# A change to a kernel

A Trainium2 kernel in raw Bass. Each change is traced through the code before it is run; then its result is given, and at the end why.

## The inputs

From the reference program:

~~~python
D_MODEL = 1024
BATCH = 1
SEQ = 128
DEPTH = 2
DEC_BATCH = 1
DEC_SEQ = 512
PAST_LEN = 128
GRID_W = 64
HEAD_DIM = 64
A_HEADS = 8
A_KV_HEADS = 2
B_HEADS = 8
NA_ROWS = 8
NA_COLS = 16
Q_BLOCK = 128
ROPE_THETA = 10000.0
D_INNER = 2 * D_MODEL
SSD_HEAD_DIM = 64
SSD_HEADS = D_INNER // SSD_HEAD_DIM
SSD_GROUPS = 4
SSD_STATE = 128
SSD_CONV = 5
SSD_CHUNK = 128
D_FF = 2816
N_MOD = 9
N_ATTN_LAYERS = (DEPTH + 1) // 2
N_SSD_LAYERS = DEPTH // 2
EPS = 1e-6
A_Q = A_HEADS * HEAD_DIM
A_KV = A_KV_HEADS * HEAD_DIM
B_W = B_HEADS * HEAD_DIM
ATTN_IN = A_Q + 2 * A_KV + 3 * B_W
ATTN_OUT = A_Q + B_W
SSD_BC = SSD_GROUPS * SSD_STATE
SSD_CONV_DIM = D_INNER + 2 * SSD_BC
SSD_IN = D_INNER + SSD_CONV_DIM + 2 * SSD_HEADS
kernel_name = "hybrid_flow_gqa_natten_ssd_macaron"
~~~

The reference program's inputs, by name, type and shape:

~~~text
x_prompt: float32 [1, 128, 1024]
x_sample: float32 [1, 512, 1024]
cache_attn_k: float32 [1, 1, 128, 2, 64]
cache_attn_v: float32 [1, 1, 128, 2, 64]
cache_na_k: float32 [1, 1, 128, 8, 64]
cache_na_v: float32 [1, 1, 128, 8, 64]
state_ssd_fwd: float32 [1, 1, 32, 64, 128]
state_ssd_bwd: float32 [1, 1, 32, 64, 128]
c: float32 [1, 1024]
c_ctx: float32 [1024]
w_mod: float32 [2, 1024, 9216]
b_mod: float32 [2, 9216]
norm_pre: float32 [2, 3, 1024]
norm_post: float32 [2, 3, 1024]
ffn_w_gate: float32 [2, 2, 1024, 2816]
ffn_w_up: float32 [2, 2, 1024, 2816]
ffn_w_down: float32 [2, 2, 2816, 1024]
attn_w_in: float32 [1, 1024, 2304]
attn_w_out: float32 [1, 1024, 1024]
attn_q_norm: float32 [1, 64]
attn_k_norm: float32 [1, 64]
na_rpb: float32 [1, 8, 15, 31]
ssd_w_in: float32 [1, 1024, 5184]
ssd_conv_w: float32 [1, 5, 3072]
ssd_conv_b: float32 [1, 3072]
ssd_dt_bias: float32 [1, 64]
ssd_a_log: float32 [1, 2, 32]
ssd_d: float32 [1, 32]
ssd_norm: float32 [1, 2048]
ssd_w_out: float32 [1, 2048, 1024]
~~~

## The kernel

This version passes the check below. Parts that the changes do not touch are left out, as marked.

~~~python
import concourse.bass as bass
from concourse import mybir
from contextlib import ExitStack
import numpy as np
F32 = mybir.dt.float32
F32R = mybir.dt.float32r
ACT = mybir.ActivationFunctionType
ALU = mybir.AluOpType
AXX = mybir.AxisListType.X
D = 1024
KD = D // 128
CTX, LAT = 128, 512
T = CTX + LAT
# ... lines 14 to 34 left out
class Phase:
    def __init__(self, name, s, N, nk, role, w, w0=0, freer="dve"):
        self.name, self.s, self.N, self.nk, self.role = name, s, N, nk, role
# ... lines 38 to 41 left out
def phases_of(s):
# ... lines 43 to 48 left out
    if s == 1:
        return [Phase("ain", s, 18, KD, "F", "ain"), Phase("aout", s, KD, KD, "L", "aout")]
# ... lines 51 to 54 left out
def units_of(phases):
    units = []
    for p in phases:
        p.u0 = len(units)
# ... lines 59 to 68 left out
        p.u1 = len(units)
    at, freed, tenant, events = 0, {"dve": 0, "act": 0}, {}, 0
    held = None
    for i, u in enumerate(units):
# ... lines 73 to 77 left out
        u.before = [tenant[b] for b in u.banks if b in tenant]
        for b in u.banks:
            tenant[b] = u
        if u.p.name in ("guA", "guB"):
            if u.n % 2 == 0:
                held = u
            else:
                freed["dve"] += 2 * len(u.hs)
                held.freed = u.freed = freed["dve"]
                held.event = u.event = events
                u.gate = held
                events += 1
        else:
            freed[u.p.freer] += len(u.hs)
            u.freed = freed[u.p.freer]
    return units
class Steps:
    def __init__(self, eng, sem):
        self.eng, self.sem, self.n = eng, sem, 0
    def __call__(self, ins):
        ins.then_inc(self.sem, 1)
        self.n += 1
    def wait(self):
        self.eng.wait_ge(self.sem, self.n)
GROUPS, GH = 4, 8
LATE = (4, 3, 2)
PREPASS = [(j, g) for g in range(GROUPS) for j in LATE]
ITEMS = [(j, g) for j in range(BLK) for g in range(GROUPS)]
STATES = [(j, g, 1) for j, g in PREPASS] + [(j, g, w) for j, g in ITEMS for w in ((0, 1) if j == 0 else (0,) if j < BLK - 1 else ())]
class Job:
    def __init__(self, i, kind, t, b):
        self.i, self.kind, self.t, self.b = i, kind, t, b
        na = kind in ("nc", "nl")
        self.tq, self.tk, self.to = (6 + t, 10 + t, 4 + t) if na else (t, 4, t)
        self.n = {"gc": CTX, "nc": CTX, "gl": T, "nl": 2 * WIN + CTX}[kind]
        self.tiles = [(h, j) for h in range(2) for j in range(self.n // 128)]
        self.groups = [self.tiles[q:q + 4] for q in range(0, len(self.tiles), 4)]
# ... lines 115 to 120 stand in the diff
        kinds += [("nc", t, 0)] + [("nl", t, b) for b in range(4)]
    jobs = [Job(i, *k) for i, k in enumerate(kinds)]
    n, tenant = 0, {}
    for job in jobs:
        job.g0 = n
        job.before = []
        for q in range(len(job.groups)):
            job.before.append(tenant.get(q))
            tenant[q] = n
            n += 1
        job.g1 = n
    return jobs
def build(nc, d, subs):
    phases = [p for s in subs for p in phases_of(s)]
    units = units_of(phases)
    by_name = {(p.name, p.s): p for p in phases}
    last_sub = subs[-1]
    def units_in(p):
        return units[p.u0:p.u1]
    h_event = {(u.p.name[2], u.p.s, u.n // 2, h): u.event
               for u in units if u.p.name in ("guA", "guB") for h in u.hs}
    mod_at, t = {}, FIRST_MODS
    for u in units:
        if not u.place[0] and u.p.name in ("guA", "guB", "dnA") and u.u > FIRST:
            mod_at[u.u] = list(range(t, min(2 * MT, t + (2 if u.p.name == "dnA" and u.p.s == 0 else 1))))
            t += len(mod_at[u.u])
    jobs = attention_jobs()
    z_units = [u for u in units if u.p.name in ("sz", "szB")]
    ctx = ExitStack()
    with ctx:
        def sb(name, shape, dt=F32):
            return ctx.enter_context(nc.sbuf_tensor(name, shape, dt))
        def sem(name):
            return ctx.enter_context(nc.semaphore(name))
        x = sb("x", [128, KD, T])
        M0 = (nc.sbuf_base + 31) // 32 * 32
        xh = sb("xh", [128, KD, T], F32R)
        xl = sb("xl", [128, KD, T], F32R)
# ... lines 159 to 186 left out
        ident, hones, rotm = cst[:, 0:128], cst[:, 128:256], cst[:, 256:384]
        pt = at("pt", [128, 18, T], 0)
# ... lines 189 to 192 left out
        vb = at("vb", [128, 512], 57856)
        vn = at("vn", [128, 8, 512], 59904)
# ... lines 195 to 234 left out
        third = (by_name["soutA", 4].u0 + 2) % SPLITS
# ... lines 236 to 254 left out
        P = ctx.enter_context(nc.psum_tensor("P", [128, 8, 512], F32))
# ... lines 256 to 272 left out
        lo_done = sem("lo_done")
        unit_done = sem("unit_done")
        freed = {"dve": sem("freed_dve"), "act": sem("freed_act")}
# ... lines 276 to 306 left out
        kv_out = sem("kv_out")
# ... lines 308 to 311 left out
        hq_norm = sem("hq_norm")
# ... lines 313 to 315 left out
        v_tr = sem("v_tr")
        v_cp = sem("v_cp")
# ... lines 318 to 320 left out
        p_done = sem("p_done")
        pn_done = sem("pn_done")
        tr_done = sem("tr_done")
        ptr_done = sem("ptr_done")
        pv_done = sem("pv_done")
        o_hi = sem("o_hi")
        o_done = sem("o_done")
# ... lines 328 to 393 left out
        def flat(s):
            return P[:, 2 * s:2 * s + 2, :].rearrange("p b c -> p (b c)")
# ... lines 396 to 410 left out
        def queries(ap, job):
            t0 = CTX + 128 * job.b if job.kind in ("gl", "nl") else 0
            return ap[:, t0:t0 + 128]
        PRE, POST = 0, 1
# ... lines 415 to 439 left out
        SIDES = (((0, 0, CTX), (1, CTX, C)), ((1, C, T),))
# ... lines 441 to 444 left out
        WHOLE = ((0, 0, CTX), (1, CTX, T))
# ... lines 446 to 449 left out
        def _(sp):
# ... lines 451 to 457 left out
            def load_unit(u):
                if u.u >= 2:
                    sp.wait_ge(lo_done, u.u - 1)
                sp.dma_start(raw[:, u.u % 2, 0:u.p.nk * 128], d[u.p.w][u.p.w0 + u.n]).then_inc(arrived[u.u % 2], 16)
            def load_first(k):
# ... lines 463 to 466 left out
                dst = mraw[:, :, :].rearrange("p a b -> p (a b)") if k == 6 else wfirst[:, k % 7, :]
                sp.dma_start(dst, d["wfirst"][k]).then_inc(first_in[k], 16)
# ... lines 469 to 477 left out
            for dst, src in ((bmod[:, :, :], d["bmod"]), (npre[:, :, :, :], d["npre"]),
                             (npost[:, :, :, :], d["npost"]), (cst[:, :], d["cst"])):
                sp.dma_start(dst, src).then_inc(in_sem, 16)
# ... lines 481 to 485 left out
            def attention_inputs(p):
                sp.wait_ge(unit_done, p.u0)
                for dst, src in ((gqk[:, :], d["gqk"]), (kc[:, :, :], d["kc"]),
                                 (vc[:, :], d["vc"]), (trig[:, :, :], d["trig"])):
                    sp.dma_start(dst, src).then_inc(attn_in, 16)
            def ssd_inputs(p):
                sp.wait_ge(unit_done, p.u0)
                sp.wait_ge(mod_mac, made(2 * MT))
                for dst, src in ((tri[:, :, :], d["tri"]), (cw[:, :, :], d["cw"]), (svec[:, :], d["svec"]), (scst[:, :], d["scst"])):
                    sp.dma_start(dst, src).then_inc(ssd_in, 16)
            def ssd_states(p):
                sp.wait_ge(unit_done, p.u0)
                sp.dma_start(sbw[:, 3, :], d["s0"][1]).then_inc(st_in, 16)
                sp.dma_start(sf[:, :], d["s0"][0]).then_inc(st_in, 16)
                sp.wait_ge(lo_done, p.u0 + 2)
# ... lines 501 to 513 left out
            for u in units:
                p = u.p
                if p.name == "aout" and u.u == p.u0 + 6:
                    sp.wait_ge(unit_done, p.u0 + 1)
                    load_conditions()
                if p.name == "soutA" and u.u == p.u0 + 2:
# ... lines 520 to 524 left out
                if p.name == "ain" and u.u == p.u0 + 8:
                    attention_inputs(p)
                if p.name == "sz" and u.u == p.u0 + 2:
# ... lines 528 to 539 left out
            sp.wait_ge(kv_out, 32)
            sp.wait_ge(out_sem, 16 * (1 + KD // 2))
        @block.gpsimd
        def _(pool):
# ... lines 544 to 551 left out
            def blocks(j, t):
                n = 2 * j + t
                if n == 0:
                    pool.wait_ge(rows_done, 2)
                    pool.wait_ge(unit_done, by_name["soutA", 4].u0)
# ... lines 557 to 618 left out
            for u in units:
# ... lines 620 to 626 left out
                if u.p.name == "sx" and u.u == u.p.u1 - 1:
                    scan()
        @block.scalar
        def _(act):
            def high(u):
# ... lines 632 to 634 left out
                n = u.p.nk * 128
                nc.scalar.copy(wh[:, u.u % SPLITS, 0:n], raw[:, u.u % 2, 0:n]).then_inc(hi_done, 1)
            def square(kind, s, h, k):
# ... lines 638 to 649 left out
                src = x if kind == PRE else ft
                nc.scalar.square(sq_slot(h, k), half(src[:, k, :], h)).then_inc(sq_done[h], 1)
# ... lines 652 to 661 left out
            def first_copy(k):
# ... lines 663 to 665 left out
                nc.scalar.copy(first_rows[:, k % 2, :], P[:, 6 + k % 2, 0:256]).then_inc(first_cp, 1)
            def first_shifted(k):
                for h in range(2):
                    act.wait_ge(t_done[h], k + 1)
                for c, t0, t1 in WHOLE:
                    nc.scalar.activation(xh[:, k, t0:t1], ft[:, k, t0:t1], ACT.Identity, bias=mod[:, k, c:c + 1]).then_inc(xh_done[c], 1)
# ... lines 672 to 682 left out
            def quad_copy(s, h):
                act.wait_ge(quad_sum[h], s)
                nc.scalar.copy(sq_slot(h, 1), norm_total(PRE, s, h)).then_inc(quad_cp[h], 1)
# ... lines 686 to 697 left out
            def shifted(s, h, k):
                act.wait_ge(t_done[h], KD * s + k + 1)
                for c, t0, t1 in SIDES[h]:
                    ins = nc.scalar.activation(xh[:, k, t0:t1], ft[:, k, t0:t1], ACT.Identity, bias=mod[:, SHIFT[s] + k, c:c + 1])
                ins.then_inc(xh_done[h], 1)
            def post_square(s, h, u, k):
                act.wait_ge(freed["dve"], u.freed)
                square(POST, s, h, k)
            def window0(s, i, last):
                if i:
                    post_square(s, 1, units[by_name[last].u0 + KD + i - 1], i - 1)
                else:
                    if s != 1:
                        nc.scalar.preload_act_table_set(LOG_EXP)
                    post_square(s, 0, units[by_name[last].u0 + KD - 1], KD - 1)
# ... lines 713 to 723 left out
            def window1(s, i, last):
                if i == 0:
                    post_square(s - 1, 1, units[by_name[last].u1 - 1], KD - 1)
# ... lines 727 to 737 left out
            def head_square(k):
                act.wait_ge(freed["dve"], units[by_name["ain", 1].u0 + AHEAD + k].freed)
                if k >= 2:
                    act.wait_ge(hq_sum, k - 1)
                nc.scalar.square(sqb[:, k % 2, :], pt[:, k, :]).then_inc(hq_sq, 1)
            def head_root(k):
                r = rsb[:, k % 2, :]
                act.wait_ge(hq_sum, k + 1)
                if k >= 2:
                    act.wait_ge(hq_norm, k - 1)
                nc.scalar.activation(two(r), P[:, 6:8, 0:C], ACT.Ln, bias=eps[:, 0:1], scale=1.0 / HD).then_inc(hq_log, 1)
                act.wait_ge(hq_log, k + 1)
                nc.scalar.activation(r, r, ACT.Exp, scale=-0.5).then_inc(hq_root, 1)
            def prepare(i):
                if i == 0:
                    head_square(0)
                if i < 5:
                    head_root(i)
                    if i < 4:
                        head_square(i + 1)
            def load_bias(t):
                act.dma_start(tb[t % 2][:, :], d["bias"][t]).then_inc(tb_in[t % 2], 16)
            def exps(job):
                i, q = job.i, job.i % 4
                if i >= 2:
                    act.wait_ge(tr_done, jobs[i - 2].g1)
                for h in range(2):
                    act.wait_ge(nm_done, maxima(job, h))
                    nc.scalar.activation(pb[:, i % 2, h, 0:job.n], score(job)[:, h, :], ACT.Exp, bias=st[:, 1, q, h:h + 1],
                                         scale=1.0 if job.kind[0] == "n" else HD ** -0.5,
                                         accum_out=st[:, 2, q, h:h + 1]).then_inc(p_done, 1)
            def shares(job):
                i, q = job.i, job.i % 4
                act.wait_ge(rc_done, i - 15)
                for h in range(2):
                    p = pb[:, i % 2, h, 0:job.n]
                    nc.scalar.activation(p, p, ACT.Copy, scale=st[:, 3, q, h:h + 1]).then_inc(pn_done, 1)
            def turn(job):
                i = job.i
                if i >= 2:
                    act.wait_ge(pv_done, i - 1)
                for q, group in enumerate(job.groups):
# ... lines 780 to 798 stand in the diff
                    if i < len(jobs):
# ... lines 800 to 807 stand in the diff
                if n == 20:
                    for i in range(4):
                        act.wait_ge(z_out[i], 16 * len(z_units[i::4]))
                act.wait_ge(conv_done, q + 3)
                nc.scalar.activation(xs[:, n, 0:CTX], cv[:, b, 0:CTX], ACT.Silu)
                nc.scalar.activation(xs[:, n, CTX:T], cv[:, b, CTX + 4:T + 4], ACT.Silu).then_inc(xs_done, 1)
            def decays(m):
                A = nc.scalar.activation
                if m == 0:
                    nc.scalar.preload_act_table_set(LOG_EXP)
                    act.wait_ge(sp_dve, 1)
                    A(ex[0:64, :], neg[0:64, :], ACT.Exp).then_inc(sp_act, 1)
                    act.wait_ge(sp_dve, 2)
                    A(sp_ln[0:64, :], up[0:64, :], ACT.Ln).then_inc(sp_act, 1)
                    act.wait_ge(ssd_in, 64)
                    A(arow, arow, ACT.Exp).then_inc(sp_act, 1)
                    nc.scalar.copy(identr, ident)
                    nc.scalar.copy(tmaskr, tmask)
                if m == 2:
                    act.wait_ge(dt_floor, 1)
                    A(lndt[:, :, :], lndt[:, :, :], ACT.Ln).then_inc(ln_done, 1)
                if m == 3:
                    act.wait_ge(dec_sum, 1)
                    A(wdt[:, :, :, :], P[:, 6, 0:320].rearrange("p (w j h) -> p w j h", w=2, j=BLK), ACT.Exp).then_inc(dec_exp, 1)
                    A(cd[:, :, :], P[:, 7, 0:320].rearrange("p (j h) -> p j h", j=BLK), ACT.Exp).then_inc(dec_exp, 1)
                if m == 4:
                    act.wait_ge(dec_sum, 2)
                    A(ec[:, :, :, :], P[:, 6, 0:320].rearrange("p (w j h) -> p w j h", w=2, j=BLK), ACT.Exp).then_inc(dec_exp, 1)
                if m in (5, 6):
                    act.wait_ge(rows_sum, m - 4)
                    if m == 6:
                        act.wait_ge(rows_done, 1)
                    nc.scalar.copy(hi_rows.bitcast(F32R), flat(3)[:, 0:T]).then_inc(rows_hi, 1)
            def scan():
                A = nc.scalar.activation
                act.wait_ge(xs_done, XT + BCT + 2)
                for g in range(GROUPS):
# ... lines 845 to 847 left out
                    nc.scalar.copy(btok[:, 0:128 * len(LATE)], P[:, 5, 0:128 * len(LATE)]).then_inc(b_cp, 1)
                def tokens_of(j):
                    act.wait_ge(b_tr, GROUPS + j + 1)
                    act.wait_ge(s_sum, sum(1 for x in STATES[len(PREPASS):] if x[0] < j) + len(PREPASS))
                    nc.scalar.copy(btok[:, :], P[:, 7, :]).then_inc(b_cp, 1)
# ... lines 853 to 866 left out
                for i in range(-1, len(ITEMS)):
                    nxt = i + 1
                    if nxt < len(ITEMS):
# ... lines 870 to 873 left out
                        nc.scalar.copy(xtok[:, nxt % 2, :], P[:, 2, :]).then_inc(x_cp, 1)
# ... lines 875 to 883 left out
                def high_y(f):
                    act.wait_ge(y_done, GROUPS * (BLK - 1) + f // 4 + 1)
                    act.wait_ge(off_done, len(ITEMS) - GROUPS)
                    nc.scalar.copy((xh if f < KD else yh)[:, f % KD, :], xs[:, f, :]).then_inc(y_high, 1)
# ... lines 888 to 912 left out
            for u in units:
# ... lines 914 to 919 left out
                if where == "L0" and i:
                    post_square(s, 0, units[p.u0 + i - 1], i - 1)
# ... lines 922 to 929 left out
                if s == 2 and p.name == "guA" and u.u == p.u0 + 2 * AHEAD:
# ... lines 931 to 938 left out
                elif p.name == "sx":
                    q, n = u.u - p.u0, u.n
# ... lines 941 to 943 left out
                    nc.scalar.copy(pad[:, b, 2:2 + CTX], acc(u)[:, 0, 0:CTX])
                    nc.scalar.copy(pad[:, b, CTX + 6:C + 6], acc(u)[:, 0, CTX:C])
                    nc.scalar.copy(pad[:, b, C + 6:T + 6], acc(u)[:, 1, :]).then_inc(pad_done, 1)
                    if q:
                        convolved(units[u.u - 1])
                    if u.u == p.u1 - 1:
                        convolved(u)
                elif p.name in ("sz", "szB"):
# ... lines 952 to 959 left out
                    nc.scalar.activation(z, acc(u), ACT.Silu).then_inc(freed["act"], len(u.hs))
                    act.wait_ge(freed["act"], u.freed)
# ... lines 962 to 965 left out
                if p.name == "sx" and u.u == p.u0:
                    decays(6)
                if p.name == "ain" and u.u == p.u1 - 1:
                    attention(p)
                if p.name == "sx" and u.u == p.u1 - 1:
# ... lines 971 to 975 left out
        def _(dve):
# ... lines 977 to 980 left out
            def low(u):
                dve.wait_ge(arrived[u.u % 2], 16 * (u.u // 2 + 1))
                dve.wait_ge(hi_done, u.u + 1)
                n = u.p.nk * 128
                V.tensor_tensor(wl[:, u.u % SPLITS, 0:n], raw[:, u.u % 2, 0:n],
                                wh[:, u.u % SPLITS, 0:n].bitcast(F32), ALU.subtract).then_inc(lo_done, 1)
# ... lines 987 to 1016 left out
            def lows(s, h, k):
                dve.wait_ge(xh_done[h], KD * s + k + 1)
                for c, t0, t1 in SIDES[h]:
                    ins = V.scalar_tensor_tensor(xl[:, k, t0:t1], ft[:, k, t0:t1], mod[:, SHIFT[s] + k, c:c + 1],
                                                 xh[:, k, t0:t1].bitcast(F32), ALU.add, ALU.subtract)
# ... lines 1022 to 1048 left out
            def mod_tile(t):
# ... lines 1050 to 1052 left out
                w, products = mraw[:, t % 2, :], nbuf[:, 0:D]
                for c in range(2):
                    if t == FIRST_MODS:
                        dve.wait_ge(silu_c, 4)
                    V.scalar_tensor_tensor(products if c == 0 else w, w, 1.0, sc[c][:, :], ALU.mult, ALU.mult,
                                           accum_out=mod[:, t, c:c + 1]).then_inc(mod_mac, 1)
            def head_norm(k):
                dve.wait_ge(attn_in, 16 * 4)
                dve.wait_ge(hq_root, k + 1)
                V.scalar_tensor_tensor(pt[:, k, :], pt[:, k, :], gqk[:, k // 4:k // 4 + 1], rsb[:, k % 2, :],
                                       ALU.mult, ALU.mult).then_inc(hq_norm, 1)
            def rope(k):
                dve.wait_ge(rot_done, k + 1)
                dve.wait_ge(hq_norm, k + 1)
                V.tensor_tensor(turned[:, :], P[:, 6, :], trig[:, 1, :], ALU.mult).then_inc(at_free, 1)
                me(V.tensor_tensor(pt[:, k, CTX:T], pt[:, k, CTX:T], trig[:, 0, :], ALU.mult))
                me.wait()
                dve.wait_ge(at_free, k + 1)
                V.tensor_tensor(pt[:, k, CTX:T], pt[:, k, CTX:T], turned[:, :], ALU.add).then_inc(roped, 1)
                dve.wait_ge(roped, k + 1)
            def prepare(i):
# ... lines 1074 to 1077 left out
                if i == 6:
                    dve.wait_ge(va_tr, 1)
                    V.tensor_copy(vt[:, :, :], flat(3)[:, 0:T].rearrange("p (b c) -> p b c", b=BLK)).then_inc(at_free, 1)
            def bias(job):
# ... lines 1082 to 1085 left out
                me(V.tensor_tensor(score(job)[:, :, 0:2 * WIN], score(job)[:, :, 0:2 * WIN], table, ALU.add))
# ... lines 1087 to 1102 left out
            def shares(job):
                i, q = job.i, job.i % 4
                dve.wait_ge(p_done, 2 * i + 2)
# ... lines 1106 to 1114 left out
            def take(job):
                i = job.i
                o = P[:, out_bank(job), 0:128]
                if job.kind == "nl":
                    o = o.rearrange("p (c r) -> p r c", r=8)
                    hi, lo = [grid(m[:, job.to, CTX:T])[:, :, 16 * job.b:16 * job.b + 16] for m in (xh, xl)]
                else:
                    hi, lo = [queries(m[:, job.to, :], job) for m in (xh, xl)]
                dve.wait_ge(pv_done, i + 1)
                V.tensor_copy(hi, o).then_inc(o_hi, 1)
                dve.wait_ge(o_hi, i + 1)
                V.tensor_tensor(lo, o, hi.bitcast(F32), ALU.subtract).then_inc(o_done, 1)
            def attention(p):
                for i in range(len(jobs) + 2):
                    if 1 <= i <= len(jobs):
                        shares(jobs[i - 1])
                    if i < len(jobs):
                        front(jobs[i])
                    if i >= 2:
                        take(jobs[i - 2])
                    if i + 1 < len(jobs) and jobs[i + 1].kind == "nl":
                        bias(jobs[i + 1])
                dve.wait_ge(kv_out, 32)
            def decays(m):
                if m == 0:
                    v, mx, e, u = dtr[0:64, :], sp_max[0:64, :], ex[0:64, :], up[0:64, :]
                    ng, ln = neg[0:64, :], sp_ln[0:64, :]
                    dve.wait_ge(freed["dve"], units[by_name["sdt", 4].u0].freed)
# ... lines 1143 to 1174 left out
                if m == 3:
                    dve.wait_ge(ln_done, 1)
                    for src, dst in ((da, cols_a), (lndt, cols_d)):
                        rows = dst.rearrange("p j (g w k h) -> p j g w k h", g=GROUPS, w=2, k=4)
                        heads = src[:, :, :].rearrange("p j (w g h) -> p j w g h", w=2, g=GROUPS)
                        for w in range(2):
                            for k in range(4):
                                if src is da or k >= 2:
                                    ins = V.tensor_scalar(rows[:, :, :, w, k, :], heads[:, :, w, :, :],
                                                          -1.0 if src is da and k >= 2 else 1.0, None, ALU.mult)
# ... lines 1185 to 1189 left out
                if m in (5, 6):
                    t = m - 5
                    rows, hi = rk_rows[:, t, :], hi_rows
                    dve.wait_ge(rows_hi, t + 1)
                    me(V.tensor_scalar(rows, flat(3)[:, 0:T], kmask[:, 0:1], None, ALU.mult))
                    me.wait()
                    me(V.scalar_tensor_tensor(rows, hi, kmask[:, 1:2], rows, ALU.mult, ALU.add))
# ... lines 1197 to 1200 left out
            def scan():
                heads = lambda ap: ap.rearrange("p (h q) -> p h q", h=GH)
                def weighted(n, src):
# ... lines 1204 to 1206 left out
                    V.tensor_tensor(heads(xw[:, n % 2, :]), heads(src), bc_last(wdt[:, w, j, GH * g:GH * g + GH], HD),
                                    ALU.mult).then_inc(xw_done, 1)
                def take(n):
# ... lines 1210 to 1219 left out
                    if w == 0:
                        src = dst = sf[:, cols]
                        bank = 7
                    else:
                        src, dst = sbw[:, j - 1, cols], sbw[:, j - 2, cols]
# ... lines 1225 to 1228 left out
                    else:
                        me(V.tensor_tensor(heads(dst), heads(src), decay, ALU.mult))
                        me.wait()
                    V.tensor_tensor(dst, dst, P[:, bank, :], ALU.add).then_inc(s_done, 1)
                dve.wait_ge(lo_done, by_name["soutA", 4].u0 + 2)
# ... lines 1234 to 1242 left out
                def products(i, hf):
                    j, g = ITEMS[i]
                    dve.wait_ge(em_add, 2 * i + hf + 1)
                    dve.wait_ge(cb_done, j + 1)
                    m = em[:, i % 2, 512 * hf:512 * hf + 512].rearrange("p (h l) -> p h l", h=4)
                    V.tensor_tensor(m, m, bc_mid(P[:, 3, 128 * g:128 * g + 128], 4), ALU.mult).then_inc(m_done, 1)
# ... lines 1249 to 1265 left out
                def low_y(f):
                    h, l = (xh, xl) if f < KD else (yh, yl)
# ... lines 1268 to 1272 left out
                for i in range(-1, len(ITEMS)):
# ... lines 1274 to 1276 left out
                    if nxt < len(ITEMS):
# ... lines 1278 to 1289 left out
                        products(nxt, 0)
# ... lines 1291 to 1296 left out
                        products(nxt, 1)
# ... lines 1298 to 1340 left out
            def first_lows(k):
                for h in range(2):
                    dve.wait_ge(xh_done[h], k + 1)
                for c, t0, t1 in WHOLE:
                    V.scalar_tensor_tensor(xl[:, k, t0:t1], ft[:, k, t0:t1], mod[:, k, c:c + 1],
                                           xh[:, k, t0:t1].bitcast(F32), ALU.add, ALU.subtract).then_inc(xn_ready[c], 1)
            def with_bias(lo, n):
                dve.wait_ge(mod_mac, made(lo + n))
                me(V.tensor_tensor(mod[:, lo:lo + n, :], mod[:, lo:lo + n, :], bmod[:, lo:lo + n, :], ALU.add))
# ... lines 1350 to 1371 left out
            for u in units:
# ... lines 1373 to 1389 left out
                if p.name == "sx" and u.u == p.u0:
# ... lines 1391 to 1397 left out
                if p.name in ("guA", "guB"):
                    if n % 2:
# ... lines 1400 to 1403 left out
                        t, hi, lo = tokens(ht[:, :], u), tokens(hh[:, m, :], u), tokens(hl[:, m, :], u)
                        V.tensor_tensor(t, acc(u), tokens(sg[:, e % 2, :], u), ALU.mult).then_inc(freed["dve"], 2 * len(u.hs))
                        dve.wait_ge(freed["dve"], u.freed)
                        V.tensor_copy(hi, t).then_inc(hh_done, 1)
                        dve.wait_ge(hh_done, e + 1)
                        V.tensor_tensor(lo, t, hi.bitcast(F32), ALU.subtract).then_inc(h_ready, 1)
                elif p.name == "ain":
                    if n < 6:
                        ins = V.tensor_copy(tokens(pt[:, n, :], u), acc(u))
                    else:
                        factor = HD ** -0.5 if n < 10 else 1.0
                        turned_grid = grid_columns(pt[:, n, CTX:T])
                        if u.hs[0] == 0:
                            V.tensor_scalar(pt[:, n, 0:CTX], P[:, u.banks[0], 0:CTX], factor, None, ALU.mult)
                            ins = V.tensor_scalar(turned_grid[:, 0:3, :], grid(P[:, u.banks[0], CTX:C]), factor, None, ALU.mult)
                        if u.hs[-1] == 1:
                            ins = V.tensor_scalar(turned_grid[:, 3:8, :], grid(P[:, u.banks[-1], 0:C]), factor, None, ALU.mult)
                    ins.then_inc(freed["dve"], len(u.hs))
                elif p.name in ("dnA", "aout", "soutA"):
                    V.tensor_copy(tokens(ft[:, n, :], u), acc(u)).then_inc(freed["dve"], len(u.hs))
                elif p.name in ("dnB", "soutB"):
                    V.tensor_tensor(tokens(ft[:, n, :], u), tokens(ft[:, n, :], u), acc(u), ALU.add).then_inc(freed["dve"], len(u.hs))
                elif p.name == "sx":
                    q = u.u - p.u0
# ... lines 1428 to 1430 left out
                    for k in range(5):
                        src = pad[:, b, k:k + T + 4]
                        if k == 0:
                            V.tensor_scalar(cv[:, b, :], src, w[:, 0:1], w[:, 5:6], ALU.mult, ALU.add).then_inc(freed["dve"], 2)
                            dve.wait_ge(freed["dve"], u.freed)
                        else:
                            ins = V.scalar_tensor_tensor(cv[:, b, :], src, w[:, k:k + 1], cv[:, b, :], ALU.mult, ALU.add)
# ... lines 1438 to 1443 left out
                    if u.u == p.u1 - 1:
# ... lines 1445 to 1447 left out
                elif p.name == "sdt":
                    V.tensor_scalar(two(dtr[:, :]), acc(u), dtb, None, ALU.add).then_inc(freed["dve"], 2)
# ... lines 1450 to 1455 left out
                if p.name == "ain" and u.u == p.u1 - 1:
# ... lines 1457 to 1460 left out
        def _(pe):
# ... lines 1462 to 1464 left out
            def total(kind, s, h, k):
                first = k == DIRECT[kind][0]
                before = norm_before(kind, s, h)
                if first and before:
                    pe.wait_ge(lg_done[before[2]], norm_no(before[0], before[1]) + 1)
# ... lines 1470 to 1479 left out
            def quad(s, h, g):
                before = norm_before(PRE, s, h)
                if g == 0:
                    pe.wait_ge(lg_done[before[2]], norm_no(before[0], before[1]) + 1)
# ... lines 1484 to 1502 left out
                    total(POST, s - 1, 1, KD - 1)
                if place in PRE_QUAD[1]:
                    quad(s, 1, PRE_QUAD[1][place])
                if place == PRE_TOTAL[1]:
                    quad_total(s, 1)
            def first_units(us):
                def first_products(u, k):
                    if k == 0:
                        pe.wait_ge(lo_done, u.u + 1)
                    ins = products(u, k, xh, xl)
                    if k == KD - 1:
                        ins.then_inc(unit_done, 1)
                for k in range(KD):
                    for h in range(2):
                        pe.wait_ge(xn_ready[h], k + 1)
                    first_products(us[0], k)
                    if k + 2 < KD:
                        first_turn(k + 2)
                    first_products(us[1], k)
                    if k + 3 < KD:
                        first_sums(k + 3)
                    if k:
                        first_products(us[-1], k - 1)
                first_products(us[-1], KD - 1)
            def products(u, k, rh, rl):
                for w, m in ((wh, rh), (wh, rl), (wl, rh)):
                    for i, h in enumerate(u.hs):
                        ins = nc.tensor.matmul(P[:, u.banks[i], 0:C], w[:, u.u % SPLITS, k * 128:(k + 1) * 128],
                                               m[:, k, C * h:C * h + C],
                                               start=(k == 0 and w is wh and m is rh),
                                               stop=(k == u.p.nk - 1 and w is wl))
                return ins
            def unit(u):
                p, s = u.p, u.p.s
                rh, rl = {"dnA": (hh, hl), "dnB": (hh, hl), "soutB": (yh, yl)}.get(p.name, (xh, xl))
# ... lines 1538 to 1544 stand in the diff
                        for h in u.hs:
                            pe.wait_ge(h_ready, h_event[p.name[2], s, k, h] + 1)
                    if p.name == "aout" and u.n == 0:
                        pe.wait_ge(o_done, 1 + max(job.i for job in jobs if job.to == k))
                    if p.name == "soutA" and u.n == 0:
                        pe.wait_ge(y_split, k + 1)
                    if p.name == "soutB" and u.n == 0:
                        pe.wait_ge(y_split, KD + k + 1)
                    for tenth in range(10):
                        if min(p.nk - 1, tenth * p.nk // 10) == k:
                            if p.name == "ain" and not u.place[0]:
                                prepare(u.n - AHEAD, tenth, s)
                            if p.name == "szB":
                                decays((u.n, tenth), s)
                            if p.name == "sx" and u.u == p.u0:
                                decays((6, tenth), s)
                            if p.name == "soutA" and (u.n, tenth) == (2, 0):
                                gated_totals()
                            if u.place[0] == "L1":
                                window0(s, (u.place[1], tenth))
                            if u.place[0] == "F0" and s:
                                window1(s, (u.place[1], tenth))
                    ins = products(u, k, rh, rl)
                ins.then_inc(unit_done, 1)
# ... lines 1569 to 1575 stand in the diff
                    pe.wait_ge(p_done, max(2 * (i - 1), 32))
                halves = [slice(64 * h, 64 * h + 64) for h in range(2)]
                if job.kind in ("gc", "nc"):
                    for h, rows in enumerate(halves):
                        ins = nc.tensor.matmul(score(job)[:, h, :], queries(pt[rows, job.tq, :], job), pt[rows, job.tk, 0:CTX], start=True, stop=True)
                else:
                    n = LAT if job.kind == "gl" else 2 * WIN
                    for h, rows in enumerate(halves):
                        keys = pt[rows, job.tk, CTX:T]
                        if job.kind == "nl":
                            keys = keys[:, 8 * WINDOW[job.b]:8 * WINDOW[job.b] + 2 * WIN]
                        nc.tensor.matmul(score(job)[:, h, 0:n], queries(pt[rows, job.tq, :], job), keys, start=True, stop=True)
                    for h, rows in enumerate(halves):
                        ins = nc.tensor.matmul(score(job)[:, h, n:n + CTX], queries(pt[rows, job.tq, :], job),
                                               kc[rows, 0 if job.kind == "gl" else 1 + job.t, :], start=True, stop=True)
                ins.then_inc(qk_done, 1)
            def turn(job):
# ... lines 1593 to 1599 stand in the diff
                    for c, (h, j) in enumerate(group):
                        ins = nc.tensor.transpose(P[:, 4 + q, 128 * c:128 * c + 128], pb[:, i % 2, h, 128 * j:128 * j + 128], ident)
                    ins.then_inc(tr_done, 1)
# ... lines 1603 to 1608 stand in the diff
                for j in range(m):
                    for h in range(2):
                        cols = slice(64 * h, 64 * h + 64)
                        cache = slice(64 * h, 64 * h + 64) if job.kind == "gl" else slice(128 * (1 + job.t) + 64 * h, 128 * (1 + job.t) + 64 * h + 64)
                        own = slice(128 * job.t + 64 * h, 128 * job.t + 64 * h + 64)
                        if job.kind == "gc":
                            v = vt[:, 0, cols]
                        elif job.kind == "nc":
                            v = vb[:, own]
                        elif j == m - 1:
                            v = vc[:, cache]
                        else:
                            v = vt[:, 1 + j, cols] if job.kind == "gl" else vn[:, 2 * job.b + j, own]
                        c = 128 * (m * h + j)
# ... lines 1623 to 1652 stand in the diff
                    nc.tensor.matmul(P[:, 6, :], rotm, pt[:, i - 1, CTX:T], start=True, stop=True).then_inc(rot_done, 1)
                if tenth == 5 and i < 5:
                    if i:
                        pe.wait_ge(at_free, i)
                    else:
                        pe.wait_ge(xn_ready[1], KD * (s + 1))
                    pe.wait_ge(hq_sq, i + 1)
                    for b in range(2):
                        ins = nc.tensor.matmul(P[:, 6 + b, 0:C], hones, sqb[:, i % 2, b * C:(b + 1) * C], start=True, stop=True)
                    ins.then_inc(hq_sum, 1)
                if tenth == 0 and i == 6:
                    pe.wait_ge(at_free, 5)
                    for b in range(BLK):
                        ins = nc.tensor.transpose(flat(3)[:, 128 * b:128 * b + 128], pt[:, 5, 128 * b:128 * b + 128], ident)
                    ins.then_inc(va_tr, 1)
            mm = nc.tensor.matmul
            def decays(place, s):
                if place == (2, 0):
                    pe.wait_ge(sp_dve, 3)
                    pe.wait_ge(xn_ready[1], KD * (s + 1))
                    for j in range(BLK):
                        ins = nc.tensor.transpose(P[:, 7, 64 * j:64 * j + 64], dtr[0:64, chunk(j)], ident[0:64, 0:64])
                    ins.then_inc(dt_tr, 1)
                if place == (3, 0):
                    pe.wait_ge(da_done, 1)
                    for w in range(2):
                        mm(P[:, 6, 160 * w:160 * w + 160].rearrange("p (j h) -> p j h", j=BLK), tri[:, 2 + w, :],
                           da[:, :, 32 * w:32 * w + 32], start=True, stop=True)
                    mm(P[:, 7, 0:320], ones[:, :], da[:, :, :].rearrange("p j h -> p (j h)"), start=True, stop=True).then_inc(dec_sum, 1)
                if place == (4, 0):
                    pe.wait_ge(dec_exp, 2)
                    for w in range(2):
                        ins = mm(P[:, 6, 160 * w:160 * w + 160].rearrange("p (j h) -> p j h", j=BLK), tri[:, w, :],
                                 da[:, :, 32 * w:32 * w + 32], start=True, stop=True)
                    ins.then_inc(dec_sum, 1)
                if place in ((5, 0), (6, 5)):
# ... lines 1689 to 1694 left out
                    for j in range(BLK):
                        for r in range(4):
                            c = 128 * t + 32 * r
                            rows = flat(3)[32 * r:32 * r + 32, chunk(j)]
                            mm(rows, cols_d[:, j, c:c + 32], ident, start=True, stop=False)
                            ins = mm(rows, cols_a[:, j, c:c + 32], tri[:, r % 2, :], start=False, stop=True)
                    ins.then_inc(rows_sum, 1)
            def scan(last):
                pe.wait_ge(freed["dve"], last.freed)
                pe.wait_ge(rows_done, 2)
                def turn_x(j, g, bank):
                    for q in range(4):
                        ins = nc.tensor.transpose(P[:, bank, 128 * q:128 * q + 128], xs[:, 4 * g + q, chunk(j)], ident)
                    ins.then_inc(x_tr, 1)
                def turn_b(j, bank):
                    for g in range(GROUPS):
                        ins = nc.tensor.transpose(P[:, bank, 128 * g:128 * g + 128], xs[:, XT + g, chunk(j)], ident)
# ... lines 1712 to 1717 left out
                def turn_late(g):
                    for c, j in enumerate(LATE):
                        ins = nc.tensor.transpose(P[:, 5, 128 * c:128 * c + 128], xs[:, XT + g, chunk(j)], ident)
# ... lines 1721 to 1737 left out
                def products(j):
                    if j:
                        pe.wait_ge(m_done, 2 * GROUPS * j)
                    for g in range(GROUPS):
                        ins = mm(P[:, 3, 128 * g:128 * g + 128], xs[:, XT + g, chunk(j)], xs[:, XT + 4 + g, chunk(j)], start=True, stop=True)
                    ins.then_inc(cb_done, 1)
# ... lines 1744 to 1763 left out
                for i in range(-1, len(ITEMS)):
                    nxt = i + 1
                    if nxt < len(ITEMS):
# ... lines 1767 to 1773 left out
                        if nxt == 0:
                            products(0)
# ... lines 1776 to 1795 left out
                    if i >= 0:
# ... lines 1797 to 1799 left out
                        if nxt < len(ITEMS) and ITEMS[nxt][1] == 0:
                            products(ITEMS[nxt][0])
# ... lines 1802 to 1807 left out
                        for q in range(4):
# ... lines 1809 to 1811 left out
                            if j:
                                for out, h in pair:
                                    ins = mm(out, toff[:, i % 2, 64 * h:64 * h + 64], ident, start=False, stop=True)
# ... lines 1815 to 1856 left out
            for u in units:
                if u.u >= FIRST:
                    unit(u)
                if u.p.name == "ain" and u.u == u.p.u1 - 1:
                    attention(u.p)
                if u.p.name == "sx" and u.u == u.p.u1 - 1:
# ... lines 1863 to 1879 left out
def neighbourhood_tables(rpb):
    r, c = np.arange(8), np.arange(16)
    out = np.full((HEADS, 16, 8, 3, 32, 8), NEG, np.float32)
    for w, (q0, k0) in enumerate(((0, 0), (16, 8), (48, 32))):
        first = np.clip(q0 + c - 8, 0, 48)
        for i in range(16):
            for j in range(32):
                if first[i] <= k0 + j < first[i] + 16:
                    dc = k0 + j - q0 - i + 15
                    out[:, i, :, w, j, :] = rpb[:, r[None, :] - r[:, None] + 7, dc]
    return out.reshape(4, 2, 128, 3, 256).transpose(0, 2, 1, 3, 4).reshape(4, 128, 6 * 256)
def kernel(**inp):
# ... lines 1892 to 1900 left out
    I = {k: np.asarray(v) for k, v in inp.items()}
# ... lines 1902 to 1928 left out
    put("aout", units(np.concatenate([pair(a_out[:512]), a_out[512:]])))
# ... lines 1930 to 1952 left out
    kind = i // 8 % 4
# ... lines 1954 to 1957 left out
    d["kv"] = nc.dram_tensor("kv_d", (128, 10, CTX), F32, kind="ExternalOutput").ap()
# ... lines 1959 to 1962 left out
    kv = r["kv_d"].transpose(1, 0, 2).reshape(10 * 128, CTX).T
    cut = lambda a, h: a.reshape(1, 1, CTX, h, HD)
    out = (y[None, :CTX], y[None, CTX:], cut(kv[:, 0:128], 2), cut(kv[:, 128:256], 2), cut(kv[:, 256:768], 8),
           cut(kv[:, 768:1280], 8))
    return out + tuple(r["s_ctx_d"][w].T.reshape(1, 1, 32, HD, 128) for w in range(2))
SUBS = (0, 1, 2, 3, 4, 5)
~~~

## The check

Each version is built for the chip and then run in the instruction-level simulator with its race detector on. The run must end, and the outputs must be finite and agree with the reference within bounds. A version can fail by a data race, a semaphore race, a deadlock, NaN or inf, wrong values, a read of memory that it has not written, or a refusal by the build. The simulator fills memory that was never written with NaN and refuses most reads of bytes that still belong to an earlier tile.

## Change 1, to the kernel above

~~~diff
--- before.py
+++ after.py
@@ -115,6 +115,7 @@
 WIN = 128
 WINDOW = (0, 8, 24, 32)
 GLOBALS = 16
+RIDERS = [(f, b) for f in (2, 3) for b in range(4)] + [("vb", 0), ("vb", 2)]
 def attention_jobs():
     kinds = [("gl", t, b) for t in range(4) for b in range(4)] + [("gc", t, 0) for t in range(4)]
     for t in range(4):
@@ -780,19 +781,13 @@
                     act.wait_ge(tr_done, job.g0 + q + 1)
                     n = 128 * len(group)
                     nc.scalar.copy(ptr[i % 2][:, 512 * q:512 * q + n], P[:, 4 + q, 0:n]).then_inc(ptr_done, 1)
+            def rider(i):
+                f, b = RIDERS[i - 1]
+                act.wait_ge(v_tr, 2 + i)
+                dst = vb[:, 128 * b:128 * b + 256] if f == "vb" else vn[:, 2 * b:2 * b + 2, 128 * f:128 * f + 128]
+                src = P[:, 6, 256:512] if f == "vb" else P[:, 6, 256:512].rearrange("p (b c) -> p b c", b=2)
+                nc.scalar.copy(dst, src).then_inc(v_cp, 1)
             def attention(p):
-                act.wait_ge(hq_norm, 5)
-                act.wait_ge(freed["dve"], units[p.u1 - 1].freed)
-                act.dma_start(d["kv"][:, 0:2, :], pt[:, 4:6, 0:CTX]).then_inc(kv_out, 16)
-                act.dma_start(d["kv"][:, 2:10, :], pt[:, 10:18, 0:CTX]).then_inc(kv_out, 16)
-                load_bias(0)
-                for f in range(4):
-                    act.wait_ge(v_tr, f + 1)
-                    nc.scalar.copy(vn[:, :, 128 * f:128 * f + 128], flat(f).rearrange("p (b c) -> p b c", b=8)).then_inc(v_cp, 1)
-                act.wait_ge(v_tr, 5)
-                nc.scalar.copy(vb[:, :], P[:, 4, :]).then_inc(v_cp, 1)
-                act.wait_ge(kv_out, 32)
-                load_bias(1)
                 for i in range(len(jobs) + 1):
                     if i and jobs[i - 1].kind != "gl":
                         shares(jobs[i - 1])
@@ -800,8 +795,24 @@
                         exps(jobs[i])
                         if jobs[i].kind == "nl" and jobs[i].b == 3 and jobs[i].t < 2:
                             load_bias(jobs[i].t + 2)
+                    if i == 0:
+                        for f in range(2):
+                            act.wait_ge(v_tr, f + 1)
+                            nc.scalar.copy(vn[:, :, 128 * f:128 * f + 128], flat(2 + f).rearrange("p (b c) -> p b c", b=8)).then_inc(v_cp, 1)
+                        act.wait_ge(hq_norm, 5)
+                        act.wait_ge(freed["dve"], units[p.u1 - 1].freed)
                     if i:
                         turn(jobs[i - 1])
+                    if 1 <= i <= 2:
+                        lo, hi, k = ((0, 2, 4), (2, 10, 10))[i - 1]
+                        act.dma_start(d["kv"][:, lo:hi, :], pt[:, k:k + hi - lo, 0:CTX]).then_inc(kv_out, 16)
+                    if i == 3:
+                        load_bias(0)
+                    if i == len(RIDERS) + 2:
+                        act.wait_ge(kv_out, 32)
+                        load_bias(1)
+                    if 2 <= i <= len(RIDERS) + 1:
+                        rider(i - 1)
             def convolved(u):
                 q, n = u.u - u.p.u0, u.n
                 b = q % 2
@@ -1538,7 +1549,7 @@
                 for v in u.before:
                     pe.wait_ge(freed[v.p.freer], v.freed)
                 pe.wait_ge(lo_done, u.u + 1)
-                for k in range(p.nk):
+                for k in range(4 if p.name == "aout" and u.u == p.u0 else 0, p.nk):
                     if p.role == "F" and u.n == 0:
                         pe.wait_ge(xn_ready[u.hs[0]], KD * s + k + 1)
                     if p.name in ("dnA", "dnB") and u.n == 0:
@@ -1569,7 +1580,6 @@
             def scores_of(job):
                 i = job.i
                 if job.kind == "gl":
-                    pe.wait_ge(v_cp, 2)
                     if i:
                         pe.wait_ge(p_done, 2 * i)
                 else:
@@ -1593,7 +1603,7 @@
                 i = job.i
                 for q, group in enumerate(job.groups):
                     if job.before[q] is None:
-                        pe.wait_ge(v_cp, 5)
+                        pe.wait_ge(v_cp, 1 if q < 2 else 2)
                     else:
                         pe.wait_ge(ptr_done, job.before[q] + 1)
                     pe.wait_ge(pn_done, 2 * i + group[-1][0] + 1)
@@ -1603,6 +1613,8 @@
             def weigh(job):
                 i = job.i
                 pe.wait_ge(ptr_done, job.g1)
+                if job.kind == "nc":
+                    pe.wait_ge(v_cp, 2 + len(RIDERS))
                 if i >= 1:
                     pe.wait_ge(o_done, i if job.kind == "gl" else i - 1)
                 m = job.n // 128
@@ -1623,30 +1635,53 @@
                         ins = nc.tensor.matmul(P[64 * h:64 * h + 64, out_bank(job), 0:128], v, ptr[i % 2][:, c:c + 128],
                                                start=(j == 0), stop=(j == m - 1))
                 ins.then_inc(pv_done, 1)
+            def rider(i):
+                f, b = RIDERS[i - 1]
+                pe.wait_ge(ptr_done, jobs[i].before[2] + 1)
+                pe.wait_ge(v_cp, 1 + i)
+                for r in range(2):
+                    out = P[:, 6, 256 + 128 * r:384 + 128 * r]
+                    if f == "vb":
+                        ins = nc.tensor.transpose(out, pt[:, 14 + b + r, 0:CTX], ident)
+                    else:
+                        k0 = CTX + 8 * WINDOW[b] + WIN * r
+                        ins = nc.tensor.transpose(out, pt[:, 14 + f, k0:k0 + WIN], ident)
+                ins.then_inc(v_tr, 1)
             def attention(p):
                 pe.wait_ge(freed["dve"], units[p.u1 - 1].freed)
                 pe.wait_ge(at_free, 6)
-                for f in range(4):
-                    for b in range(4):
-                        for r in range(2):
-                            k0 = CTX + 8 * WINDOW[b] + WIN * r
-                            c = 128 * (2 * b + r)
-                            ins = nc.tensor.transpose(flat(f)[:, c:c + 128], pt[:, 14 + f, k0:k0 + WIN], ident)
-                    ins.then_inc(v_tr, 1)
-                pe.wait_ge(v_cp, 3)
-                for f in range(4):
-                    ins = nc.tensor.transpose(P[:, 4, 128 * f:128 * f + 128], pt[:, 14 + f, 0:CTX], ident)
-                ins.then_inc(v_tr, 1)
                 pe.wait_ge(roped, 5)
                 for i in range(len(jobs) + 2):
                     if i < len(jobs) and (jobs[i].kind == "gl" or jobs[i - 1].kind == "gl"):
                         scores_of(jobs[i])
+                    if i == 0:
+                        for f in range(2):
+                            for b in range(4):
+                                for r in range(2):
+                                    k0 = CTX + 8 * WINDOW[b] + WIN * r
+                                    c = 128 * (2 * b + r)
+                                    ins = nc.tensor.transpose(flat(2 + f)[:, c:c + 128], pt[:, 14 + f, k0:k0 + WIN], ident)
+                            ins.then_inc(v_tr, 1)
                     if i + 1 < len(jobs) and jobs[i].kind != "gl":
                         scores_of(jobs[i + 1])
                     if i >= 2:
                         weigh(jobs[i - 2])
+                    if 2 <= i <= len(RIDERS) + 1:
+                        rider(i - 1)
                     if 1 <= i <= len(jobs):
                         turn(jobs[i - 1])
+                    if i == len(jobs) - 1:
+                        u = units[p.u1]
+                        pe.wait_ge(p_done, 2 * len(jobs) - 2)
+                        pe.wait_ge(lo_done, u.u + 1)
+                        for k in range(2):
+                            begun(u, k)
+                    if i == len(jobs):
+                        for k in range(2, 4):
+                            begun(u, k)
+            def begun(u, k):
+                pe.wait_ge(o_done, 1 + max(job.i for job in jobs if job.to == k))
+                products(u, k, xh, xl)
             def prepare(i, tenth, s):
                 if tenth == 0 and 1 <= i <= 5:
                     pe.wait_ge(hq_norm, i)
~~~

### Trace

1. Hunks in order.
   - `RIDERS`: ten entries, f=2,3 with b=0..3, then ("vb",0) and ("vb",2).
   - ACT `rider(i)`: reads P bank 6 columns 256:512, writes `vn` or `vb`, waits `v_tr`, increments `v_cp`.
   - ACT `attention`: the opening block goes. Two V copies, the kv DMAs, both bias loads and the riders move into the job loop.
   - PE `unit`: the first `aout` unit starts at k=4.
   - `scores_of`: the `v_cp` 2 wait goes.
   - `turn`: the first-tenant wait becomes 1 or 2.
   - `weigh`: an nc job waits `v_cp` 12.
   - PE `rider`, PE `attention`, `begun`: transposes move, and `aout` products start early.

2. Job numbers. The job list is 16 gl (0..15), 4 gc (16..19), then four times (1 nc, 4 nl), so 40 jobs. A gl job has 10 tiles and 3 groups, in banks 4, 5 and 6, the last in columns 0:256. An nl job has 6 tiles, in banks 4 and 5. `jobs[i].before[2]` for gl i>=1 is 3(i-1)+2. PE and ACT call `rider(1..10)` at loop i=2..11, so every rider runs among gl jobs.

3. Can scores of job 0 start without `v_cp` 2? The old transposes used `flat(0..3)`, banks 0-7. The new ones use `flat(2+f)`, banks 4-7. Scores need four banks for gl; the body of `score` is left out, but the old wait of 2 (flats 0 and 1) agrees with banks 0-3. PE has waited `units[p.u1 - 1].freed`, `at_free` 6 and `roped` 5. Job 1 waits `p_done` 2. This closes.

4. Who protects banks 4-7 after the first V transposes? `turn(jobs[0])` waits `v_cp` 1 for q=0,1 (banks 4,5, copied by f=0) and 2 for q=2 (bank 6, copied by f=1). The first `weigh` waits `ptr_done` 3. ACT issues those copies after both V copies, and the Trainium skill's PSUM page states a strict FIFO queue for ScalarE, so bank 7 is free too.

5. Start-up cycle? PE i=0: scores 0, `v_tr` 1, 2. ACT i=0: `exps(0)`, two copies (`v_cp` 1, 2). DVE: `front(0)`, then `shares(0)` after `p_done` 2. PE i=1: scores 1, then `turn(0)`. ACT i=1: `exps(1)`, `turn(0)`. PE i=2: scores 2 at `p_done` 4, `weigh(0)`, `rider(1)` needing `v_cp` 2 and `ptr_done` 3, then `turn(1)`. ACT i=2: `exps(2)`, `turn(1)`, `rider(1)` at `v_tr` 3. No cycle.

6. Rider counts. PE rider 1 waits `v_cp` 2, rider 5 waits 6, rider 10 waits 11. ACT rider 1 waits `v_tr` 3, rider 10 waits 12, and then `v_cp` is 12. `weigh` on nc waits `2 + len(RIDERS)` = 12. Only PE increments `v_tr` and only ACT increments `v_cp`. The nl jobs follow nc 20 on PE, so they inherit the wait.

7. Rider data. f=2, b=3 reads `pt[:,16]` at two windows of 128 and writes `vn[:, 6:8, 256:384]`, which `weigh` reads as `vn[:, 2b+j, 128t+64h..]`. ("vb",2) reads pt 16 and 17 and writes `vb[:, 256:512]`. Source and destination are 256 elements each. fp32 ACT reads of PSUM and writes to SBUF are legal.

8. Bank 6 is shared by turn group 2 (0:256) and a rider (256:512). For middle trip i=5: PE `rider(5)` waits `ptr_done` 15 and `v_cp` 6, so ACT is finished with both halves. PE `turn(jobs[5])` then writes group 2. ACT `turn(jobs[5])` waits for its `tr_done`, copies, then does `rider(5)`. PE `turn(jobs[6])` comes after `rider(6)`, which waits `v_cp` 7. This is ordered. Transposes clear bits of the bank but leave the other half's data, and nothing accumulates there.

9. The last trip differs. At PE i=12 there is no rider. `turn(jobs[11])` group 2 waits `ptr_done` 33 and `pn_done` 24. ACT `rider(10)` at i=11 comes after the copy that makes `ptr_done` 33. Does anything else hold PE back? `scores_of(12)` waits `p_done` 24, from `exps(11)`, which precedes `rider(10)`. `weigh(10)` waits `ptr_done` 33 and `o_done` 10. Neither covers `v_cp` 12. So PE's write of bank 6 columns 0:256 is not formally ordered with ACT's read of columns 256:512.

10. How near is that pair? The bytes are disjoint, so no value changes through overlap of addresses. A simultaneous access would be a bank collision by the PSUM page. Between `ptr_done` 33 and group 2, PE has ten `weigh` matmuls and eight transposes on its in-order path. ACT has a single 256-column copy, about 186 + 213 ns by the ScalarE page, and its `v_tr` 12 was raised earlier. Overlap in time is very unlikely, but a checker that orders whole banks could object.

11. kv and bias. `pt[:,4:6]` and `pt[:,10:18]` go out at i=1 and 2, after `hq_norm` 5 and the last `freed`. `load_bias(0)` is at i=3, `load_bias(1)` at i=12 after `kv_out` 32 and after ACT rider 10 waited `v_tr` 12. If `tb[1]` lies over pt 14-17, its last reader is finished. First use is job 21. Placement of `pb` and `ptr` is left out; pt 14-17 now stay live through i=11, so an overlap there cannot be tested.

12. `begun`. Is bank use safe? The unit's banks follow from lines left out. Counting two banks per tile over six banks, sub 0 has 44 + 16 = 60 tiles and `ain` 18, so 156 banks, 156 mod 6 = 0: bank 0. `p_done` 78 means exps of job 38 are done; job 39, of odd parity, should hold the other score pair (banks 2,3, by the double-buffered wait `2 * (i - 1)`). Turns use 4,5 and outputs 6,7. No later scores follow.

13. Could `lo_done, u.u + 1` hang? DVE's `low` placement is left out, but DVE's own `scan` waits `lo_done` of `soutA` u0+2 before any unit of that phase, which shows lows issued two units ahead. The same lead covers the first `aout` unit before DVE `attention`.

14. `begun(u, k)` for k=0..3 waits `o_done` 17..20, from gc jobs 16..19, long past at i=39, 40. Start is given only at k=0. `unit` resumes at k=4 with `stop` at k=7, so all eight slices are summed once. Skipped tenths 0..4 carry nothing for an `aout` unit of place L0: PE hooks there are for L1, F0 and named phases. `u` is set at i=39 and used at i=40.

15. Weighing. The counts, data and accumulation close. The riskiest access is ACT `rider(10)` against `turn(jobs[11])` in bank 6: different bytes, held apart by PE's longer work though by no semaphore. In the middle trips `pe.wait_ge(v_cp, 1 + i)` closes it. A pass is more likely than not, with a bank-level race as the main alternative and unseen aliasing behind it.

Verdict before the run: it passes the check (chance of passing: 66 in 100).

### Result

The version failed with a data race.

~~~text
PsumBankConflict: PSUM bank conflict (core 0): PE WRITE(P) and the earlier Activation READ(P) both use PSUM bank 6, partitions 0-31, and nothing orders them: the earlier instruction is Activation instruction #326 and engine PE is only synchronized with Activation instructions through #325.
Prior Instruction I-2589 : ACT TensorCopy wait:S[v_tr]>=12 out=[dt.float32@vb_61_set+256:[[512, 128], [1, 256]]] in=[dt.float32@P_set+3328:[[4096, 128], [1, 256]]]  update:S[v_cp]++1
Current Instruction I-16408 :  PE Matmult wait:S[pn_done]>=24 out=[dt.float32@P_set+3072:[[4096, 128], [1, 128]]] in=[dt.float32@cst_set:[[384, 128], [1, 128]], dt.float32@pb_63_set+2304:[[2560, 128], [1, 128]]] start_tensor_calc=True stop_tensor_calc=True is_transpose=True tile_size=(128, 128) tile_position=(0, 0) 
~~~

## Trying a fix

Step 9 already found this fault. Activation #326 is `rider(10)`, reading bank 6 from column 256. PE's group 2 write in `turn(jobs[11])` is synchronized only through #325. Trip i=12 lacks a wait for `v_cp` 12, which a repair can supply before that turn.

~~~diff
--- before.py
+++ after.py
@@ -1669,4 +1669,6 @@
                     if 2 <= i <= len(RIDERS) + 1:
                         rider(i - 1)
+                    if i == len(RIDERS) + 2:
+                        pe.wait_ge(v_cp, 2 + len(RIDERS))
                     if 1 <= i <= len(jobs):
                         turn(jobs[i - 1])
~~~

`v_cp` reaches 12 only when ACT `rider(10)` completes, so PE then orders its bank 6 write after that read. ACT needs `v_tr` 12 for it, raised by PE one trip earlier, so no cycle arises. Middle trips already have their waits. The remaining risk is a fault hidden behind this one: the bank or weight slot of `begun`, or what `tb[1]` overlays, both resting on left-out lines. Chance of passing: 86 in 100.

The patched version passed the check.

The pass confirms that the bank 6 pair is now ordered; it was not run on a chip. The patch cures the fault with a little more order than needed: all of `turn(jobs[11])` waits, so groups 0 and 1, in banks 4 and 5, give up their freedom to overlap `rider(10)`. A wait inside `turn` ahead of group 2 would keep it. The remark on `begun` and `tb[1]` was a guess at left-out lines.

## Why change 1 failed

The rule on the Trainium skill's PSUM page goes by bank and quadrant, not by address, so disjoint columns need a semaphore too. Before the change all V copies preceded the job loop, and the first tenants of the turn banks waited `v_cp` 5.

On a chip (not run), the page says a simultaneous access raises `PSUM_COLLISION` and can corrupt a read. PE's ten matmuls and eight transposes in between probably outlast one short copy, but nothing guarantees it.

The trace in hindsight. The forecast was wrong although step 9 found the exact pair. Step 10 treated a bank-level objection as something the checker "could" raise and let estimated durations stand in for a semaphore. Step 15 then ranked it below a pass on "different bytes". The check counts ordering, so the missing wait fails on every schedule.

Step 12's "156 banks" rests on unit lists and a bank assignment that are not printed, so it closes nothing by itself; the patched version keeps the `begun` code and its waits, and it passed. The other counts (`ptr_done` 33, `v_cp` 12, `v_tr` 12, `o_done` 17 to 20) recount correctly. Step 8 names its trip wrongly: `rider(5)` and `turn(jobs[5])` run in trip i=6, not i=5, though the waits it gives for them are right. No second fault showed.

To carry over. When temporary work borrows the free half of a PSUM bank and its own waits order the regular tenant, check the first tenant after the last borrower: where another engine makes the borrower's read in the same quadrants, it must be ordered after that read, even when the columns are disjoint and the timing looks generous.
